# A change to a kernel

A Trainium2 kernel in raw Bass. Each change is traced through the code before it is run; then its result is given, and at the end why.

## The inputs

From the reference program:

~~~python
D_MODEL = 1024
BATCH = 1
SEQ = 256
DEPTH = 1
CHUNK = 64
EPS = 1e-6
LRU_WIDTH = D_MODEL
LRU_HEADS = 8
LRU_HEAD_DIM = LRU_WIDTH // LRU_HEADS
LRU_CONV = 4
LRU_C = 8.0
CONV_WIDTH = D_MODEL
CONV_GROUPS = 8
CONV_K = 3
N_BRANCHES = 2
IN_COLS = 2 * LRU_WIDTH + 3 * CONV_WIDTH + N_BRANCHES * D_MODEL
PEER_HEADS = 8
PEER_NKEYS = 128
PEER_N = PEER_NKEYS * PEER_NKEYS
PEER_DKEY = 256
PEER_HALF = PEER_DKEY // 2
PEER_TOPK = 16
PEER_BLOCK = 128
DEPTH_2 = 2
N_MIXERS = 4
ROPE_THETA = 500000.0
Q_BLOCK = 128
LN_EPS = 1e-5
RMS_EPS = 1e-6
MAX_POS_OFFSET = 4096
DIFF_HEADS = 8
DIFF_HEAD_DIM = 64
FOX_HEADS = 16
FOX_HEAD_DIM = 64
MLA_HEADS = 16
MLA_NOPE = 64
MLA_ROPE = 32
MLA_V = 64
MLA_Q_RANK = 384
MLA_KV_RANK = 256
MOBA_HEADS = 16
MOBA_HEAD_DIM = 64
MOBA_BLOCK = 256
MOBA_TOPK = 3
MOBA_Q_CHUNK = 32
PARTIAL_ROT = 64 // 4
D_FF = 2816
CONV_WIDTH_2 = 3
DEEPNORM_ALPHA = (2 * DEPTH_2) ** 0.25
DEEPNORM_BETA = (8 * DEPTH_2) ** -0.25
_drawn_inputs = setup_inputs
def setup_inputs(seed=0):
    out = dict(first_inputs(seed))
    for name, value in second_inputs(seed + 1).items():
        if name != "x":
            out[name + "_2"] = value
    return out
def setup_inputs(seed=0):
    import zlib
    import numpy as np
    out = dict(_drawn_inputs(seed))
    spreads = {}
    factors = {'b_a': 37.703,
     'b_x': 25.341,
     'diff_lambda_q2_2': 8.0,
     'diff_lambda_k2_2': 8.0,
     'diff_subln_g_2': 86.277,
     'ffn_conv_b_2': 8.0,
     'diff_lambda_q1_2': 64.0,
     'diff_lambda_k1_2': 8.0}
    for name, (base, spread) in spreads.items():
        noise = np.random.default_rng([zlib.crc32(name.encode()), seed]).standard_normal(out[name].shape)
        drawn = base * np.exp(spread * noise) if base else spread * noise
        out[name] = __import__('jax').numpy.asarray(drawn.astype(out[name].dtype))
    for name, factor in factors.items():
        out[name] = (out[name] * factor).astype(out[name].dtype)
    return out
~~~

## The kernel

This version passes the check below. Parts that the changes do not touch are left out, as marked.

~~~python
import math
from contextlib import ExitStack
import numpy as np
import concourse.bass as bass
from concourse import mybir
F32 = mybir.dt.float32
F32R = mybir.dt.float32r
I32 = mybir.dt.int32
U32 = mybir.dt.uint32
ALU = mybir.AluOpType
ACT = mybir.ActivationFunctionType
AX = mybir.AxisListType
SEQ, D = 256, 1024
PARTS = 128
TB = SEQ // PARTS
KC = D // PARTS
# ... lines 17 to 19 left out
HEADS, NKEYS = 8, 128
# ... lines 21 to 24 left out
SCALE = 64 ** -0.5
# ... lines 26 to 30 left out
NP = 17
IDENT, PERM, IOTA, FREQ, HSEL = 0, 128, 256, 384, 385
# ... lines 33 to 41 stand in the diff
class Chain:
    def __init__(self, eng, sem):
        self.eng, self.sem, self.base, self.n = eng, sem, 0, 0
        self.it, self.per = None, 0
    def enter(self, it, per, rounds_before=0):
        self.it, self.per = it, per
        self.start, self.first = self.base + self.n, rounds_before
# ... lines 49 to 51 left out
        self.base, self.n, self.it = self.start + rounds * self.per, 0, None
    def step(self, ins):
        ins.then_inc(self.sem, 1)
        self.n += 1
        return ins
    def wait(self):
        if self.it is None:
            self.eng.wait_ge(self.sem, self.base + self.n)
        else:
            self.eng.wait_ge(self.sem, (self.it - self.first) * self.per + (self.base + self.n))
    def link(self, ins):
        self.step(ins)
        self.wait()
# ... lines 65 to 78 left out
class Piece:
    def __init__(self, phase, k, it=0, per=0):
        assert per % RING == 0 or isinstance(it, int)
        self.n = (start_of(phase) if phase else 0) + k
        self.it, self.per = it, per
        if isinstance(it, int):
            self.n, self.it, self.per = self.n + it * per, 0, 0
    @property
    def slot(self):
        return self.n % RING
    @property
    def before(self):
        return self.n // RING if isinstance(self.it, int) else self.it * (self.per // RING) + self.n // RING
    @property
    def count(self):
        return self.n // RING + 1 if isinstance(self.it, int) else self.it * (self.per // RING) + (self.n // RING + 1)
    @property
    def held(self):
        return HELD.get(self.n) if isinstance(self.it, int) else None
    @property
    def passed_by(self):
        return sum(1 for n in HELD if n < self.n and n % RING == self.slot)
    @property
    def free(self):
        return self.before - self.passed_by
    @property
    def done(self):
        return self.count - self.passed_by
    @property
    def loads(self):
        return 16 * self.count if isinstance(self.it, int) else self.it * (16 * self.per // RING) + 16 * (self.n // RING + 1)
    def later(self, k):
        p = Piece(None, 0)
        p.n, p.it, p.per = self.n + k, self.it, self.per
# ... lines 113 to 122 stand in the diff
    return Piece(f"ffn{l}", 3 * n - 1 if n else 0, it, 12)
def piece_up(l, n, it=0):
    return Piece(f"ffn{l}", 3 * n if n else 1, it, 12)
def piece_out(l, n, it=0):
# ... lines 127 to 135 left out
def build(nc, x, w_mix, w_gate, w_out, w_query, keys, u_tab, v_tab, diff_qk, diff_v, diff_out,
# ... lines 137 to 139 left out
    with ctx:
        def sb(name, shape, dt=F32):
# ... lines 142 to 148 stand in the diff
        h_tok = sb("h_tok", [PARTS, TB * D])
        x_parts = sb("x_parts", [PARTS, 2 * KC * SEQ], F32R)
        xh, xl = x_parts[:, 0:KC * SEQ], x_parts[:, KC * SEQ:]
        yh = sb("yh", [PARTS, 2 * SEQ], F32R)
        yl = sb("yl", [PARTS, 2 * SEQ], F32R)
        consts = sb("consts", [PARTS, NCONST])
        params = sb("params", [PARTS, KC * NP])
        spare = sb("spare", [PARTS, SEQ])
        ffn_params = spare[:, 0:2 * FF_CHUNKS * 4]
        subln = sb("subln", [PARTS, PARTS])
        stats = sb("stats", [PARTS, 56])
# ... lines 160 to 183 left out
        arena = sb("arena", [PARTS, ARENA])
        ps = ctx.enter_context(nc.psum_tensor("ps", [PARTS, 8 * HALF], F32))
        def bank(b, lo=0, n=HALF):
            return ps[:, b * HALF + lo:b * HALF + lo + n]
# ... lines 188 to 195 left out
        def halves(b):
            return bank(b).rearrange("p (h t) -> p t h", h=2)
# ... lines 198 to 214 left out
        def part(lo, n):
            return arena[:, lo:lo + n]
        def at(t, start, n):
            return t[:, bass.ds(start, n)]
        def chunk_of(t, k):
# ... lines 220 to 225 stand in the diff
        perm = consts[:, PERM:PERM + PARTS]
# ... lines 227 to 236 stand in the diff
        rows = part(20992, 2 * D)
        mask = part(23040, 512)
# ... lines 239 to 245 left out
        lam_prod = part(27392, 128)
# ... lines 247 to 250 left out
        vb_sb, cv, yb, ybb, sq, inner, tg, gg = (part(mx + 256 * n, 256) for n in range(1, 9))
        tm = part(mx + 2304, 512)
# ... lines 253 to 272 stand in the diff
        o_tok = part(6144, TB * D)
        qk = [part(8192 + 512 * n, 512) for n in range(2)]
# ... lines 275 to 295 left out
        mx4, nb4, l4, rl4 = (stats[:, 14 + 4 * n:18 + 4 * n] for n in range(4))
        nlam = stats[:, 30:31]
        rl2 = stats[:, 32:34]
        lam2 = stats[:, 34:36]
        osq, ovar, orstd = (stats[:, 36 + 2 * n:38 + 2 * n] for n in range(3))
# ... lines 301 to 307 stand in the diff
            return PARTS * (t + 1)
        slot_loaded, slot_high, slot_low, slot_done = (
            [sem(f"slot_{what}{s}") for s in range(RING)] for what in ("loaded", "high", "low", "done"))
        x_loaded = [sem(f"x_loaded{b}") for b in range(TB)]
        ffn_params_loaded = sem("ffn_params_loaded")
# ... lines 313 to 319 stand in the diff
        turned_high, xc_high, merged_high, coef_high = (
            sem(n) for n in ("turned_high", "xc_high", "merged_high", "coef_high"))
# ... lines 322 to 328 left out
        pst_ready, xc_ready, vb_ready, cv_done = (sem(n) for n in ("pst_ready", "xc_ready", "vb_ready", "cv_done"))
        bb_used, sq_ready, inner_ready, tg_ready = (sem(n) for n in ("bb_used", "sq_ready", "inner_ready", "tg_ready"))
        ga_used, tm_ready, tm_used, ri_ready = (sem(n) for n in ("ga_used", "tm_ready", "tm_used", "ri_ready"))
        tt_ready, decay_ready, m_ready, root_ready = (sem(n) for n in ("tt_ready", "decay_ready", "m_ready", "root_ready"))
        merged_ready = sem("merged_ready")
# ... lines 334 to 340 stand in the diff
        for kind, own in (("diff", ("partners_loaded", "rope_done", "osq_ready", "ovar_ready", "orstd_ready")), ("fox", ("o_high",))):
            att_sems.append({n: sem(f"{kind}_{n}") for n in (
# ... lines 343 to 369 left out
        def all_pairs(eng, body, n=4, chain=None, steps=0, unrolled=False):
# ... lines 371 to 382 left out
            if chain:
# ... lines 384 to 400 stand in the diff
            with eng.Fori(0, 28) as it:
                for j in range(5, 9):
                    step(j, it)
            for j in range(NKEYS - 11, NKEYS):
                step(j, 0)
        def ffn_steps(eng, step, chain=None, steps=0):
# ... lines 407 to 417 left out
        def _(sp):
            def load(p, src, n=D):
                if not (isinstance(p.before, int) and p.before == 0):
                    sp.wait_ge(slot_low[p.slot], p.before)
                sp.dma_start(cols(raw, p, 0, n), src).then_inc(slot_loaded[p.slot], 16)
            def pick(t, i):
                return t[i] if isinstance(i, int) else t[bass.ds(i, 1)].rearrange("o p n -> (o p) n")
            def mix_round(c):
                for g in range(MIX_GROUPS):
                    if opening(c) and g == 2:
                        sp.dma_start(lambdas, lambdas_in.partition_broadcast(PARTS)).then_inc(small_loaded, 16)
                        sp.dma_start(subln[:, :], subln_in.partition_broadcast(PARTS)).then_inc(small_loaded, 16)
                    load(Piece("mix", g, c, 8), pick(w_mix[g], c))
                load(Piece("mix", 7, c, 8), pick(w_gate, c), 2 * PARTS)
            for b in range(TB):
# ... lines 433 to 442 stand in the diff
                if it == 0:
# ... lines 444 to 453 stand in the diff
                if j == NKEYS - 9:
                    sp.wait_ge(coef_low, NKEYS - 24)
                    sp.wait_ge(h_kept, 16)
                    sp.dma_start(h_back, h_saved).then_inc(h_back_loaded, 16)
                if j == NKEYS - 7:
                    sp.dma_start(rope[:, 0:SEQ].bitcast(I32), positions_in.partition_broadcast(PARTS)).then_inc(pos_loaded, 16)
                if j == NKEYS - 6:
                    sp.dma_start(mask, mask_in).then_inc(mask_loaded, 16)
                if j >= NKEYS - 2:
                    n = j - (NKEYS - 2)
                    sp.dma_start(fbias[:, 16 * n:16 * n + 16], forget_bias_in.rearrange("h o -> o h").partition_broadcast(PARTS)
# ... lines 465 to 472 stand in the diff
            outer_steps(sp, outer_step)
            def attention_weights(kind, v_src, qk_src, out_src):
                if kind == "fox":
# ... lines 476 to 478 left out
                    sp.wait_ge(slot_low[p.slot], p.before)
                    sp.dma_start(by_head[:, :, 0:16], from_head[:, :, 0:16]).then_inc(forget_loaded, 16)
                    sp.dma_start(by_head[:, :, 16:], from_head[:, :, 0:PARTS - 16]).then_inc(slot_loaded[p.slot], 16)
# ... lines 482 to 488 left out
                def partners(n):
                    s = att_sems[0]
                    sp.wait_ge(s["qk_ready"], n + 1)
# ... lines 492 to 506 left out
            def ffn_weights(l):
                def step(n, it):
                    if n < FF_CHUNKS - 1:
                        load(piece_gate(l, n + 1, it), pick(ffn_in[l], it * 8 + (2 * n + 2)))
                        load(piece_up(l, n + 1, it), pick(ffn_in[l], it * 8 + (2 * n + 3)))
                    load(piece_out(l, n, it), pick(ffn_out[l], it * 4 + n))
# ... lines 513 to 519 left out
            for n in range(2 * TB):
                sp.wait_ge(normed, 6 * 2 * TB + n + 1)
                sp.dma_start(out[:, n // 2, n % 2 * HALF:(n % 2 + 1) * HALF], h_tok[:, n * HALF:(n + 1) * HALF]).then_inc(stored, 16)
            sp.wait_ge(stored, 16 * 2 * TB)
        @block.gpsimd
        def _(pool):
            pool.memset(stats[:, :], -0.5).then_inc(pool_ready, 1)
            pool.memset(filler, 1.0).then_inc(filler_ready, 1)
            pool.memset(zeros, 0.0).then_inc(zeros_ready, 1)
# ... lines 529 to 535 left out
            second = Piece("mix", 1)
            pool.wait_ge(slot_low[0], 1)
            pool.wait_ge(slot_high[second.slot], 1)
            pool.tensor_tensor(cols(low, second), cols(raw, second), cols(high, second).bitcast(F32), ALU.subtract).then_inc(slot_low[second.slot], 1)
# ... lines 540 to 560 stand in the diff
            with pool.Fori(0, HEADS) as it:
# ... lines 562 to 566 left out
        def _(a):
            chain = Chain(a, act_steps)
            for b in range(TB):
                a.dma_start(h_tok[:, b * D + HALF:(b + 1) * D], x[:, b, HALF:D]).then_inc(x_loaded[b], 16)
# ... lines 571 to 575 left out
            def sum_squares(k, b, centred):
# ... lines 577 to 580 left out
                bias = negmean[:, b:b + 1] if centred else 0.0
                squares_of_h = tmp if k < 2 else part(0, TB * D)
                a.activation(squares_of_h[:, b * D:(b + 1) * D], h_tok[:, b * D:(b + 1) * D], ACT.Square,
                             bias=bias, accum_out=sumsq[:, b:b + 1]).then_inc(sumsq_ready, 1)
# ... lines 585 to 598 left out
            def ahead(p, n=D):
                if p.n + RING < TOTAL:
                    take_high(p.later(RING), n)
            def evacuate_turned(k, quarters, gain=None):
                for n in quarters:
# ... lines 604 to 606 left out
                    else:
                        for i in range(4):
                            c = 4 * (n % 2) + i
                            ins = a.activation(turned_part(xh, n)[:, i], bank(4 + n, i * PARTS, PARTS), ACT.Copy,
                                               scale=params[:, c * NP + gain:c * NP + gain + 1])
# ... lines 612 to 635 left out
            def mix_round(c, last=False):
# ... lines 637 to 665 left out
                a.activation(ti, bank(5, SEQ, SEQ), ACT.Tanh, scale=0.5, bias=pst[:, HBX:HBX + 1]).then_inc(ri_ready, 1)
                a.wait_ge(ri_ready, c + 1)
                a.activation(tt, tr, ACT.Tanh, scale=pst[:, SP4:SP4 + 1], bias=pst[:, SP4:SP4 + 1]).then_inc(tt_ready, 1)
                a.activation(decay, tr, ACT.Exp, scale=pst[:, NSP4:NSP4 + 1],
                             bias=pst[:, NSP4:NSP4 + 1]).then_inc(decay_ready, 1)
# ... lines 671 to 679 left out
            merged_high_part(KC - 1)
# ... lines 681 to 691 stand in the diff
                    a.wait_ge(slot_done[p.slot], p.done)
                    if it >= 1:
                        a.wait_ge(score_done, it)
# ... lines 695 to 702 stand in the diff
                    if k % OF_ROUND == 0:
# ... lines 704 to 706 left out
                        for b in range(TB):
                            ins = a.activation(sc[it % 2][:, b * HALF:(b + 1) * HALF], bank(2 * (it % 2) + b), ACT.Copy)
# ... lines 709 to 715 stand in the diff
                if 2 <= j < NKEYS - HOLD:
# ... lines 717 to 729 stand in the diff
                if j + 2 < NKEYS:
                    coef_high_part(j + 2, it)
# ... lines 732 to 735 left out
            def turned_group_high(k, g):
                a.wait_ge(turned, 4 * k + g + 1)
                a.activation(xh[:, g * HALF:(g + 1) * HALF], bank(GROUP_BANKS[g]), ACT.Copy, scale=subln_column).then_inc(turned_high, 1)
            def attention(kind, s, k_turn):
                if kind == "diff":
# ... lines 741 to 746 left out
                    a.activation(ident_r, ident, ACT.Copy).then_inc(mask_high, 1)
# ... lines 748 to 770 left out
                def exponentials(it, e):
                    a.wait_ge(s["max_ready"], it * 2 + (e + 1))
                    for m in range(4):
                        n = keys_of(m % 2)
                        src = bank(2 * e + m // 2, m % 2 * SEQ, n) if kind == "diff" else sm[:, m * SEQ:m * SEQ + n]
                        ins = a.activation(pr[:, m * SEQ:m * SEQ + n], src, ACT.Exp,
                                           scale=SCALE, bias=nb4[:, m:m + 1], accum_out=l4[:, m:m + 1])
# ... lines 778 to 783 left out
                def result_before(it, e):
                    a.wait_ge(s["orstd_ready"], it * 2 + e)
                    for t in range(TB):
                        ins = a.activation(at(o_tok, it * 256 + (t * D + e * 128 - 128), PARTS), bank(7, t * PARTS, PARTS), ACT.Copy,
                                           scale=orstd[:, t:t + 1])
# ... lines 789 to 860 left out
            def ffn(l):
# ... lines 862 to 877 left out
                def step(n, it):
                    if n + 1 < FF_CHUNKS:
                        hidden(n + 1, it, first=(opening(it) and n == 0))
                        ahead(piece_out(l, n, it))
# ... lines 882 to 896 left out
        def _(pe):
# ... lines 898 to 911 left out
            def project_in(p, dst, opens=False):
                pe.wait_ge(slot_low[p.slot], p.count)
                for k in range(KC):
                    if opens and k % 2 == 0:
                        pe.wait_ge(xT_ready, k // 2 + 1)
                    ins = products(dst, (cols(high, p, k * PARTS, PARTS), cols(low, p, k * PARTS, PARTS)),
                                   (chunk_of(xh, k), chunk_of(xl, k)), k == 0, k == KC - 1)
                ins.then_inc(slot_done[p.slot], 1)
            both = x_parts[:, :].rearrange("p (h k t) -> p h k t", h=2, k=KC)
            def project_in_halves(p, b):
                pe.wait_ge(slot_low[p.slot], p.count)
                for k in range(KC):
                    pe.matmul(bank(b).rearrange("p (h t) -> p h t", h=2), cols(high, p, k * PARTS, PARTS), both[:, :, k, :],
                              start=(k == 0), stop=False)
                    ins = pe.matmul(bank(b, 0, SEQ), cols(low, p, k * PARTS, PARTS), chunk_of(xh, k), start=False, stop=(k == KC - 1))
                ins.then_inc(slot_done[p.slot], 1)
# ... lines 928 to 1013 left out
            for it in range(ROUNDS):
                for q in range(0 if it else 2, 4):
                    if it >= 1:
                        pe.wait_ge(gelu_ready, it * OF_ROUND - 3 + q)
                    project_in(piece_query(4 * it + q), bank(4 + q, 0, SEQ))
                for k in range(it * OF_ROUND, (it + 1) * OF_ROUND):
                    if k % OF_ROUND < 4:
                        query_copied(it, k % OF_ROUND)
                    else:
                        pe.wait_ge(gelu_ready, k - 3)
                    project_in(piece_u(k), bank(4 + k % 4, 0, SEQ))
                    if k % OF_ROUND == 0:
                        if it >= 2:
                            pe.wait_ge(sc_ready, it - 1)
                        for q in range(4):
                            query_copied(it, q)
                            for t in range(TB):
                                ins = pe.matmul(bank(2 * (it % 2) + t, q * PARTS, PARTS),
# ... lines 1032 to 1044 stand in the diff
                    project_out(piece_v(j, it), *y_parts(j, NKEYS), 0, first=(j == 0))
                else:
                    project_tile(piece_v(j), 0, *y_parts(j, NKEYS), 0, first=False, last=(j == NKEYS - 1))
# ... lines 1048 to 1278 left out
                def step(n, it):
                    if n + 1 < FF_CHUNKS:
                        if not (opening(it) and n == 0):
                            pe.wait_ge(s["hid_ready"], it * 4 + n)
                        gate_and_up(n + 1, it)
                    if n < FF_CHUNKS - HOLD:
                        pe.wait_ge(s["hid_low"], it * 4 + (n + 1))
                        project_out(piece_out(l, n, it), *y_parts(n, FF_CHUNKS), 0, first=(opening(it) and n == 0))
                    elif n > FF_CHUNKS - HOLD:
                        held_out(n - 1, 0)
# ... lines 1289 to 1300 left out
        def _(v):
# ... lines 1302 to 1307 left out
            def ahead(p, n=D):
                if p.n + RING < TOTAL:
                    take_low(p.later(RING), n)
# ... lines 1311 to 1492 left out
            v.tensor_reduce(lam2, pairs, AX.X, ALU.add).then_inc(lamdot_ready, 1)
# ... lines 1494 to 1500 left out
            link(v.tensor_scalar(subln[:, :], subln[:, :], 1.0 - LAMBDA_INIT, None, ALU.mult))
            v.wait_ge(consts_loaded, 16)
# ... lines 1503 to 1510 stand in the diff
            finish(M_OUT + (KC - 1) * SEQ, KC)
# ... lines 1512 to 1531 left out
            for q in range(2):
                p = piece_query(q)
                v.wait_ge(slot_done[p.slot], p.done)
                v.tensor_reduce(tiles_of(qs[:, q * SEQ:(q + 1) * SEQ]), by_tile_and_half(4 + q).rearrange("p t h n -> p t n h"),
                                AX.X, ALU.add).then_inc(q_summed, 1)
                ahead(p)
# ... lines 1538 to 1550 stand in the diff
            def rest_of(b, q):
                return rest[:, (b * 4 + q) * PARTS:(b * 4 + q + 1) * PARTS]
# ... lines 1553 to 1556 left out
            for it in range(ROUNDS):
# ... lines 1558 to 1567 left out
                v.wait_ge(sc_ready, it + 1)
# ... lines 1569 to 1611 left out
                chain.step(ins)
                ahead(u[10])
                chain.wait()
                for m in range(4):
# ... lines 1616 to 1622 stand in the diff
                for b in range(TB):
                    ins = v.tensor_tensor(weights4[:, b], shifted[:, b], shifted[:, b, :, 0:1].to_broadcast([PARTS, 2, 16]), ALU.subtract)
# ... lines 1625 to 1627 left out
                for n, (by, op) in enumerate(((4, ALU.logical_shift_right), (15, ALU.bitwise_and))):
                    link(v.tensor_single_scalar(digit, posu, by, op))
                    link(v.tensor_copy(digitf, digit))
                    chain.step(v.tensor_tensor(eqs4, digits3.unsqueeze(3).to_broadcast([PARTS, 4, 16, 16]), iota16, ALU.is_equal))
                    ahead(u[12 + 2 * n])
                    chain.wait()
                    chain.step(v.tensor_tensor(eqs4, eqs4, idx4[:, :, n, :].unsqueeze(2).to_broadcast([PARTS, 4, 16, 16]), ALU.mult))
# ... lines 1635 to 1683 stand in the diff
                    v.wait_ge(tile_done[b], 2 + n % 2 + 1)
                    cs = slice(n * HALF, (n + 1) * HALF)
                    ins = v.tensor_tensor(h_tok[:, cs], h_back[:, cs], bank(n), ALU.add)
# ... lines 1687 to 1721 left out
            def attention(kind, s, k_turn):
# ... lines 1723 to 1804 left out
                def pair_of_diff(it, e, last=False):
                    first = opening(it) and e == 0
# ... lines 1807 to 1910 left out
                def step(n, it):
                    if n + 1 < FF_CHUNKS:
                        hidden(n + 1, it)
                        ahead(piece_out(l, n, it))
# ... lines 1915 to 1956 left out
    params = np.zeros((PARTS, KC, NP), np.float32)
# ... lines 1958 to 2008 left out
~~~

## The check

Each version is built for the chip and then run in the instruction-level simulator with its race detector on. The run must end, and the outputs must be finite and agree with the reference within bounds. A version can fail by a data race, a semaphore race, a deadlock, NaN or inf, wrong values, a read of memory that it has not written, or a refusal by the build. The simulator fills memory that was never written with NaN and refuses most reads of bytes that still belong to an earlier tile.

## Change 1, to the kernel above

~~~diff
--- before.py
+++ after.py
@@ -33,9 +33,10 @@
 NCONST = 401
 ROUNDS, OF_ROUND = 4, 16
 EARLY = ROUNDS * OF_ROUND
-SCRATCH = 44
+PAIRS, LEAD = (NKEYS - EARLY) // 2, 3
+GROUPS = PARTS // 4
 SLOTS = HEADS * 16
-ZERO_PARTS = 32
+ZERO_PARTS = 16
 HOLD = 4
 FILLERS = 10
 ARENA = 32768
@@ -113,10 +114,8 @@
         return p
 def piece_query(q):
     return Piece(f"query{q // 4}", q % 4)
-def piece_u(k, it=0):
-    return Piece(f"early{k // OF_ROUND}", k % OF_ROUND) if k < EARLY else Piece("inner", k - EARLY, it, 4)
-def block_of(k):
-    return k + SCRATCH if k < NKEYS - SCRATCH else k - (NKEYS - SCRATCH)
+def piece_u(k):
+    return Piece(f"early{k // OF_ROUND}", k % OF_ROUND) if k < EARLY else Piece("inner", k - EARLY)
 def piece_v(j, it=0):
     return Piece("outer", j, it, 4)
 def piece_gate(l, n, it=0):
@@ -142,7 +141,7 @@
             return ctx.enter_context(nc.sbuf_tensor(name, shape, dt))
         def sem(name):
             return ctx.enter_context(nc.semaphore(name))
-        routed = nc.dram_tensor("routed", (NKEYS, PARTS, SEQ), F32, kind="Internal").ap()
+        routed = nc.dram_tensor("routed", (NKEYS, PARTS, PARTS), F32, kind="Internal").ap()
         raw = sb("raw", [PARTS, RING * D])
         high = sb("high", [PARTS, RING * D], F32R)
         low = sb("low", [PARTS, RING * D], F32R)
@@ -220,6 +219,19 @@
             return t[:, k * SEQ:(k + 1) * SEQ]
         def activations_of(j, it=0):
             return at(arena, it * (4 * SEQ) + j * SEQ, SEQ)
+        def groups_until(p):
+            return min(GROUPS, max(0, (p - LEAD + 1) * GROUPS // (PAIRS - LEAD)))
+        def first_of(g):
+            return PARTS - 4 * (g + 1)
+        def scattered_group(g):
+            return bank(g % 4).rearrange("p (t j) -> p t j", t=4)
+        def group_of(g, j, j_end):
+            t = PARTS + first_of(g)
+            return arena[:, :].rearrange("p (j t) -> p j t", t=SEQ)[:, j:j_end, t:t + 4].rearrange("p j t -> p t j")
+        def pair_bank(p, t, t_end):
+            return bank(4 + p % 4).rearrange("p (b t) -> p b t", b=2)[:, :, t:t_end]
+        def pair_of(p, t, t_end):
+            return part((EARLY + 2 * p) * SEQ, 2 * SEQ).rearrange("p (b t) -> p b t", b=2)[:, :, t:t_end]
         def turned_part(t, n):
             return t[:, :].rearrange("p (c t) -> p c t", c=KC)[:, 4 * (n % 2):4 * (n % 2) + 4, n // 2 * PARTS:(n // 2 + 1) * PARTS]
         ident = consts[:, IDENT:IDENT + PARTS]
@@ -227,10 +239,15 @@
         iota = consts[:, IOTA:IOTA + PARTS]
         freq = consts[:, FREQ:FREQ + 1]
         head_sel = consts[:, HSEL:HSEL + 16]
-        slot_index = h_tok[:, 0:SEQ].bitcast(U32)
-        slot_weight = h_tok[:, SEQ:2 * SEQ]
-        u_sum = [h_tok[:, (2 + n) * SEQ:(3 + n) * SEQ] for n in range(2)]
-        routed_part = [h_tok[:, (4 + n) * SEQ:(5 + n) * SEQ] for n in range(4)]
+        slot_index = subln[:, :].bitcast(U32)
+        slot_weight, slot_i, slot_j = (h_tok[:, SEQ * n:SEQ * (n + 1)].rearrange("p (b n) -> p b n", b=TB) for n in range(3))
+        one_hot = [h_tok[:, 512 * n:512 * n + 512] for n in (1, 2)]
+        one_hot_w = [[h_tok[:, (12 + u) * PARTS:(13 + u) * PARTS] for u in range(4)],
+                     [h_tok[:, (1 + u) * PARTS:(2 + u) * PARTS] for u in range(3)] + [spare[:, PARTS:2 * PARTS]]]
+        of_i, of_j = (yh[:, PARTS * n:PARTS * (n + 1)].bitcast(F32) for n in range(2))
+        weight = spare[:, 0:PARTS]
+        minus_weight = params[:, 0:GROUPS]
+        routed_part = [h_tok[:, 0:PARTS], subln[:, :], h_tok[:, PARTS:2 * PARTS], h_tok[:, 2 * PARTS:3 * PARTS]]
         zeros = part(17408, D)
         filler = part(8192, HALF)
         tmp = part(18944, TB * D)
@@ -253,20 +270,21 @@
         tr, ti, tt, t1 = (part(mx + 2816 + 256 * n, 256) for n in range(4))
         pst = part(mx + 4096, NP)
         small = [part(mx + 4200 + 8 * n, KC) for n in range(5)]
-        keysT = part(9216, 16 * PARTS)
-        qs = part(0, 4 * SEQ)
-        sc = [part(1024 + 1024 * n, 1024) for n in range(2)]
-        rest = part(3072, 1024)
-        cand, cand2 = part(4096, 1024), part(5120, 1024)
-        eqs = part(6144, 1024)
-        top1, idxf = part(7168, 128), part(7296, 128)
-        idxu = part(7424, 128).bitcast(U32)
-        posu = part(7552, 64).bitcast(U32)
-        digit = part(7616, 64).bitcast(U32)
-        digitf = part(7680, 64)
-        best = part(7744, 64)
-        chosen = part(7808, 2 * 64)
-        expsum = part(8576, 32)
+        keysT = part(21504, 16 * PARTS)
+        tk = 23552
+        qs = part(tk, 4 * SEQ)
+        sc = [part(tk + 1024 + 1024 * n, 1024) for n in range(2)]
+        rest = part(tk + 3072, 1024)
+        cand, cand2 = part(tk + 4096, 1024), part(tk + 5120, 1024)
+        eqs = part(tk + 6144, 1024)
+        top1, idxf = part(tk + 7168, 128), part(tk + 7296, 128)
+        idxu = part(tk + 7424, 128).bitcast(U32)
+        posu = part(tk + 7552, 64).bitcast(U32)
+        digit = part(tk + 7616, 64).bitcast(U32)
+        digitf = part(tk + 7680, 64)
+        best = part(tk + 7744, 64)
+        first_place = part(tk + 7808, 32)
+        expsum = part(tk + 7840, 32)
         v_tok = part(0, TB * D)
         bias_rows = bias_parts[0:32, :]
         ones_r = yl[0:32, PARTS:2 * PARTS]
@@ -301,7 +319,7 @@
         halfpow2 = stats[:, 42:44]
         floor2 = [stats[:, 48 + 2 * n:50 + 2 * n] for n in range(2)]
         mix2 = stats[:, 52:54]
-        token = stats[:, 44:46]
+        token = stats[:, 44:45]
         sign, subln_column = stats[:, 54:55], stats[:, 55:56]
         ident_r, mask_r = yl[:, 0:PARTS], yh[:, :]
         def keys_of(t):
@@ -313,7 +331,10 @@
         consts_loaded, small_loaded, params_loaded = sem("consts_loaded"), sem("small_loaded"), sem("params_loaded")
         keys_loaded, rows_loaded, pos_loaded = sem("keys_loaded"), sem("rows_loaded"), sem("pos_loaded")
         zeros_ready, zeroed = sem("zeros_ready"), sem("zeroed")
-        scattered = [sem(f"scattered{b}") for b in range(TB)]
+        scattered, sel_turned, sel_ready = sem("scattered"), sem("sel_turned"), sem("sel_ready")
+        one_hots_ready, act_hots_ready, distance_ready = (sem(n) for n in ("one_hots_ready", "act_hots_ready", "distance_ready"))
+        group_done, group_copied, group_weighed, pair_weighed = (
+            sem(n) for n in ("group_done", "group_copied", "group_weighed", "pair_weighed"))
         routed_loaded = [sem(f"routed_loaded{n}") for n in range(4)]
         stored, bias_loaded, mask_loaded = sem("stored"), sem("bias_loaded"), sem("mask_loaded")
         h_kept, h_back_loaded = sem("h_kept"), sem("h_back_loaded")
@@ -334,7 +355,7 @@
         q_summed = sem("q_summed")
         q_ready, score_done, sc_ready, sc_used = (sem(n) for n in ("q_ready", "score_done", "sc_ready", "sc_used"))
         shifted_ready, exp_ready, chosen_ready = (sem(n) for n in ("shifted_ready", "exp_ready", "chosen_ready"))
-        u_summed, gelu_ready, coef_ready = sem("u_summed"), sem("gelu_ready"), sem("coef_ready")
+        gelu_ready, coef_ready = sem("gelu_ready"), sem("coef_ready")
         angle_ready, rope_ready, lamdot_ready, lamexp_ready = (
             sem(n) for n in ("angle_ready", "rope_ready", "lamdot_ready", "lamexp_ready"))
         att_sems = []
@@ -384,17 +405,6 @@
                 chain.leave(n - 2)
             body(n - 1, 0)
             body(n - 1, 1, last=True)
-        def inner_steps(eng, step):
-            for k in range(EARLY, EARLY + 4):
-                step(k, 0)
-            with eng.Fori(0, (NKEYS - SCRATCH - EARLY) // 4 - 1) as it:
-                for k in range(EARLY + 4, EARLY + 8):
-                    step(k, it)
-            with eng.Fori(0, SCRATCH // 4 - 1) as it:
-                for k in range(NKEYS - SCRATCH, NKEYS - SCRATCH + 4):
-                    step(k, it)
-            for k in range(NKEYS - 4, NKEYS):
-                step(k, 0)
         def outer_steps(eng, step):
             for j in range(5):
                 step(j, 0)
@@ -433,10 +443,9 @@
                 sp.dma_start(h_tok[:, b * D:b * D + HALF], x[:, b, 0:HALF]).then_inc(x_loaded[b], 16)
             sp.dma_start(params[:, :], params_in).then_inc(params_loaded, 16)
             rounds(sp, KC, mix_round)
+            sp.dma_start(keysT, keys).then_inc(keys_loaded, 16)
             for k in range(KC):
                 load(Piece("mix_out", k), w_out[k])
-            sp.wait_ge(merged_ready, KC)
-            sp.dma_start(keysT, keys).then_inc(keys_loaded, 16)
             for it in range(ROUNDS):
                 for q in range(4 * it, 4 * it + 4):
                     load(piece_query(q), w_query[q])
@@ -444,10 +453,9 @@
                     sp.wait_ge(h_ready, TB)
                     sp.dma_start(h_saved, h_tok[:, :]).then_inc(h_kept, 16)
                 for k in range(it * OF_ROUND, (it + 1) * OF_ROUND):
-                    load(piece_u(k), u_tab[block_of(k)])
-            def inner_step(k, it):
-                load(piece_u(k, it), pick(u_tab, it * 4 + block_of(k)))
-            inner_steps(sp, inner_step)
+                    load(piece_u(k), u_tab[k])
+            for k in range(EARLY, NKEYS):
+                load(piece_u(k), u_tab[k])
             def outer_step(j, it):
                 if j == NKEYS - 10:
                     sp.dma_start(ffn_params, ffn_params_in).then_inc(ffn_params_loaded, 16)
@@ -465,8 +473,10 @@
                                  ).then_inc(bias_loaded, 16)
                 load(piece_v(j, it), pick(v_tab, it * 4 + j))
                 if j == 0:
-                    for b in range(TB):
-                        sp.wait_ge(scattered[b], 16 * SLOTS)
+                    sp.wait_ge(sel_turned, 1)
+                    sp.wait_ge(scattered, 16 * SLOTS)
+                if j == 2:
+                    sp.wait_ge(group_done, GROUPS)
                 if j >= 4:
                     sp.wait_ge(coef_ready, it * 4 + (j - 3))
                 sp.dma_start(routed_part[j % 4], pick(routed, it * 4 + j)).then_inc(routed_loaded[j % 4], 16)
@@ -540,21 +550,21 @@
             cleared = routed.rearrange("j i t -> (j i t)").rearrange("(n p m) -> n p m", n=ZERO_PARTS, p=PARTS)
             pool.wait_ge(zeros_ready, 1)
             for c in range(KC):
+                pool.wait_ge(xc_ready, c + 1)
+                pool.dma_start(cleared[2 * c], zeros).then_inc(zeroed, 16)
                 pool.wait_ge(merged_ready, c + 1)
-                for n in range(c * ZERO_PARTS // KC, (c + 1) * ZERO_PARTS // KC):
-                    pool.dma_start(cleared[n], zeros).then_inc(zeroed, 16)
+                pool.dma_start(cleared[2 * c + 1], zeros).then_inc(zeroed, 16)
             inverse_roots(1, 2)
             entries = routed.rearrange("j i t -> (j i t)").unsqueeze(1)
             pool.wait_ge(zeroed, 16 * ZERO_PARTS)
             for h in range(HEADS):
                 if h % 2 == 0:
                     pool.wait_ge(chosen_ready, h // 2 + 1)
-                for b in range(TB):
-                    if h >= 1:
-                        pool.wait_ge(scattered[b], 16 * 16 * h)
-                    for n in range(b * SLOTS + 16 * h, b * SLOTS + 16 * h + 16):
-                        pool.indirect_dma_start(entries, bass.IndirectOffsetOnAxis(ap=slot_index[:, n:n + 1], axis=0),
-                                                slot_weight[:, n:n + 1], None, compute_op=ALU.add).then_inc(scattered[b], 16)
+                if h >= 1:
+                    pool.wait_ge(scattered, 16 * 16 * h)
+                for n in range(16 * h, 16 * h + 16):
+                    pool.indirect_dma_start(entries, bass.IndirectOffsetOnAxis(ap=slot_index[:, n:n + 1], axis=0),
+                                            slot_weight[:, 0, n:n + 1], None, compute_op=ALU.add).then_inc(scattered, 16)
             inverse_roots(2, 3)
             pool.memset(ones256, 1.0).then_inc(pool_ready, 1)
             s = att_sems[0]
@@ -681,11 +691,10 @@
             for c in range(2, KC - 2):
                 ahead(Piece("mix_out", c))
             norm(1, 1, [piece_query(2), piece_query(3)], False, G2)
-            slot_weight3 = slot_weight.rearrange("p (b n) -> p b n", b=TB)
             def gelu_early(k):
                 p = piece_u(k)
                 a.wait_ge(slot_done[p.slot], p.done)
-                a.activation(activations_of(block_of(k)), bank(4 + k % 4, 0, SEQ), ACT.Gelu_apprx_tanh).then_inc(gelu_ready, 1)
+                a.activation(activations_of(k), bank(4 + k % 4, 0, SEQ), ACT.Gelu_apprx_tanh).then_inc(gelu_ready, 1)
             for it in range(ROUNDS):
                 for q in range(4):
                     p = piece_query(4 * it + q)
@@ -695,8 +704,6 @@
                     if it >= 1 or q >= 2:
                         a.activation(qs[:, q * SEQ:(q + 1) * SEQ], bank(4 + q, 0, SEQ), ACT.Copy).then_inc(q_ready, 1)
                     ahead(p)
-                if it == 1:
-                    a.wait_ge(zeroed, 16 * ZERO_PARTS)
                 for k in range(it * OF_ROUND, (it + 1) * OF_ROUND):
                     ahead(piece_u(k))
                     gelu_early(k)
@@ -709,7 +716,7 @@
                         ins.then_inc(sc_ready, 1)
                     if k % OF_ROUND == OF_ROUND - 2:
                         a.wait_ge(shifted_ready, it + 1)
-                        w = slot_weight3[:, :, 32 * it:32 * it + 32]
+                        w = slot_weight[:, :, 32 * it:32 * it + 32]
                         a.activation(w, w, ACT.Exp).then_inc(exp_ready, 1)
             def coef_high_part(j, it=0):
                 a.wait_ge(coef_ready, it * 4 + (j + 1))
@@ -717,13 +724,47 @@
                     p = piece_v(j - 2, it)
                     a.wait_ge(slot_done[p.slot], p.done)
                 a.activation(y_parts(j, NKEYS)[0], activations_of(j, it), ACT.Copy).then_inc(coef_high, 1)
-            def inner_step(k, it):
-                ahead(piece_u(k, it))
-                a.wait_ge(u_summed, it * 4 + (k - EARLY + 1))
-                a.activation(activations_of(block_of(k), it), u_sum[k % 2], ACT.Gelu_apprx_tanh).then_inc(gelu_ready, 1)
-                if k in (NKEYS - 2, NKEYS - 1):
-                    coef_high_part(k - (NKEYS - 2))
-            inner_steps(a, inner_step)
+            def distance(g):
+                t = first_of(g) + 3
+                a.activation(one_hot_w[g % 2][3], iota, ACT.Abs, scale=-1.0, bias=of_j[:, t:t + 1]).then_inc(distance_ready, 1)
+            def act_hot(g):
+                t = first_of(g) + 3
+                a.wait_ge(distance_ready, g + 1)
+                a.activation(one_hot_w[g % 2][3], one_hot_w[g % 2][3], ACT.Relu,
+                             scale=minus_weight[:, t // 4:t // 4 + 1], bias=weight[:, t:t + 1]).then_inc(act_hots_ready, 1)
+            a.wait_ge(zeroed, 16 * ZERO_PARTS)
+            for p in range(PAIRS):
+                first, second = piece_u(EARLY + 2 * p), piece_u(EARLY + 2 * p + 1)
+                ahead(first)
+                t = SEQ - 4 * groups_until(p)
+                a.wait_ge(slot_done[second.slot], second.done)
+                ins = a.activation(pair_of(p, 0, t), pair_bank(p, 0, t), ACT.Gelu_apprx_tanh)
+                if t < SEQ:
+                    ins = a.activation(pair_bank(p, t, SEQ), pair_bank(p, t, SEQ), ACT.Gelu_apprx_tanh)
+                ins.then_inc(gelu_ready, 1)
+                if p == PAIRS - 1:
+                    coef_high_part(0)
+                ahead(second)
+                if p == LEAD - 2:
+                    a.wait_ge(sel_turned, 1)
+                    a.activation(yh[:, 0:2 * PARTS], bank(0, PARTS, 2 * PARTS), ACT.Copy).then_inc(sel_ready, 1)
+                    a.activation(weight, bank(0, 0, PARTS), ACT.Copy).then_inc(sel_ready, 1)
+                    a.activation(minus_weight, bank(0, 0, PARTS).rearrange("p (n u) -> p n u", u=4)[:, :, 3], ACT.Copy, scale=-1.0
+                                 ).then_inc(sel_ready, 1)
+                    a.wait_ge(sel_ready, 3)
+                    distance(0)
+                    distance(1)
+                    act_hot(0)
+                    act_hot(1)
+                for g in range(groups_until(p), groups_until(p + 1)):
+                    a.wait_ge(group_done, g + 1)
+                    if g + 2 < GROUPS:
+                        distance(g + 2)
+                    j = EARLY + 2 * (p + 1)
+                    a.activation(group_of(g, j, NKEYS), scattered_group(g)[:, :, j:], ACT.Copy).then_inc(group_copied, 1)
+                    if g + 2 < GROUPS:
+                        act_hot(g + 2)
+            coef_high_part(1)
             def outer_step(j, it):
                 if j == NKEYS - 4:
                     load_rows(0, 1)
@@ -1032,13 +1073,30 @@
                                                 qs[:, q * SEQ + t * PARTS:q * SEQ + (t + 1) * PARTS],
                                                 keysT[:, (4 * it + q) * PARTS:(4 * it + q + 1) * PARTS], start=True, stop=True)
                         ins.then_inc(score_done, 1)
-            def inner_step(k, it):
-                if k < EARLY + 4:
-                    pe.wait_ge(gelu_ready, k - 3)
-                else:
-                    pe.wait_ge(u_summed, it * 4 + (k - EARLY - 3))
-                project_in_halves(piece_u(k, it), 4 + k % 4)
-            inner_steps(pe, inner_step)
+            for p in range(PAIRS):
+                if p == LEAD - 1:
+                    pe.wait_ge(sc_ready, ROUNDS - 1)
+                    pe.wait_ge(chosen_ready, ROUNDS)
+                    for n, chosen in enumerate((slot_weight, slot_i, slot_j)):
+                        ins = pe.transpose(bank(0, n * PARTS, PARTS), chosen[:, 1], ident)
+                    ins.then_inc(sel_turned, 1)
+                pe.wait_ge(gelu_ready, EARLY + p - 3)
+                if p >= 4:
+                    weighed = sum(1 for n in range(p - 3) if groups_until(n))
+                    if weighed:
+                        pe.wait_ge(pair_weighed, weighed)
+                for half in range(2):
+                    project_in(piece_u(EARLY + 2 * p + half), bank(4 + p % 4, half * SEQ, SEQ))
+                for g in range(groups_until(p), groups_until(p + 1)):
+                    pe.wait_ge(one_hots_ready, g + 1)
+                    pe.wait_ge(act_hots_ready, g + 1)
+                    if g >= 4:
+                        pe.wait_ge(group_weighed, g - 3)
+                        pe.wait_ge(group_copied, g - 3)
+                    for u in range(4):
+                        ins = pe.matmul(bank(g % 4, u * PARTS, PARTS), one_hot[g % 2][:, u * PARTS:(u + 1) * PARTS],
+                                        one_hot_w[g % 2][u], start=True, stop=True)
+                    ins.then_inc(group_done, 1)
             def outer_step(j, it):
                 pe.wait_ge(coef_low, it * 4 + (j + 1))
                 if j < NKEYS - HOLD:
@@ -1503,8 +1561,7 @@
             link(v.tensor_tensor(lam_prod, subln[:, :], ident, ALU.mult))
             link(v.tensor_reduce(subln_column, lam_prod, AX.X, ALU.add))
             link(v.tensor_tensor(lam_prod, iota, ident, ALU.mult))
-            link(v.tensor_reduce(token[:, 0:1], lam_prod, AX.X, ALU.add))
-            v.tensor_scalar(token[:, 1:2], token[:, 0:1], float(PARTS), None, ALU.add)
+            v.tensor_reduce(token, lam_prod, AX.X, ALU.add)
             mix_round(KC - 1, last=True)
             for c in range(2):
                 ahead(Piece("mix_out", c))
@@ -1538,13 +1595,11 @@
             top4 = top1.rearrange("p (m h k) -> p m h k", m=4, h=2)
             idx4 = idxf.rearrange("p (m h k) -> p m h k", m=4, h=2)
             best4 = best.rearrange("p (m k) -> p m k", m=4)
-            places4 = chosen.rearrange("p (n m k) -> p n m k", n=2, m=4)
             candidates = cand.rearrange("p (m a b) -> p m a b", m=4, a=16)
             eqs4 = eqs.rearrange("p (m k a) -> p m k a", m=4, k=16)
             digits3 = digitf.rearrange("p (m k) -> p m k", m=4)
             iota16 = iota[:, 0:16].unsqueeze(1).unsqueeze(1).to_broadcast([PARTS, 4, 16, 16])
-            weights3 = slot_weight.rearrange("p (b n) -> p b n", b=TB)
-            index3 = slot_index.rearrange("p (b n) -> p b n", b=TB)
+            by_place = eqs.rearrange("p (b n a) -> p b n a", b=TB, a=16)
             tiles = [(b, q) for b in range(TB) for q in range(4)]
             def places(t, b, q, n):
                 return t[:, (b * 4 + q) * 16 + 8 * n:(b * 4 + q) * 16 + 8 * n + 8]
@@ -1616,7 +1671,7 @@
                     ins = v.max_index(best_of(posu, m, 1), best_of(best, m, 1), of_pair(cand2, m))
                 chain.step(ins)
                 heads = slice(32 * it, 32 * it + 32)
-                weights4 = weights3[:, :, heads].rearrange("p b (h k) -> p b h k", h=2)
+                weights4 = slot_weight[:, :, heads].rearrange("p b (h k) -> p b h k", h=2)
                 shifted = best.rearrange("p (b h k) -> p b h k", b=TB, h=2)
                 if it == 0:
                     v.wait_ge(h_kept, 16)
@@ -1635,49 +1690,67 @@
                     if n == 0:
                         ahead(u[13])
                     chain.wait()
-                    chain.step(v.tensor_reduce(places4[:, n], eqs4, AX.X, ALU.add))
+                    chain.step(v.tensor_reduce((slot_i, slot_j)[n][:, :, heads], by_place, AX.X, ALU.add))
                 chain.wait()
-                for b in range(TB):
-                    first, second = (chosen[:, 64 * n + 32 * b:64 * n + 32 * b + 32] for n in range(2))
-                    ins = v.tensor_scalar(first, first, 2.0 * PARTS, token[:, b:b + 1], ALU.mult, ALU.add)
-                chain.step(ins)
+                chain.step(v.tensor_scalar(first_place, slot_i[:, 0, heads], float(PARTS), token, ALU.mult, ALU.add))
                 v.wait_ge(exp_ready, it + 1)
                 sums = expsum[:, 0:4]
                 link(v.tensor_reduce(sums.rearrange("p (b h) -> p b h", b=TB), weights4, AX.X, ALU.add))
                 link(v.reciprocal(sums, sums))
+                v.scalar_tensor_tensor(out=slot_index[:, heads], in0=slot_j[:, 0, heads], scalar=float(PARTS * PARTS), in1=first_place,
+                                       op0=ALU.mult, op1=ALU.add)
                 for b in range(TB):
-                    first, second = (chosen[:, 64 * n + 32 * b:64 * n + 32 * b + 32] for n in range(2))
-                    v.scalar_tensor_tensor(out=index3[:, b, heads], in0=second, scalar=2.0 * PARTS * PARTS, in1=first, op0=ALU.mult, op1=ALU.add)
                     ins = v.tensor_tensor(weights4[:, b], weights4[:, b], sums[:, 2 * b:2 * b + 2].unsqueeze(2).to_broadcast([PARTS, 2, 16]), ALU.mult)
                 ins.then_inc(chosen_ready, 1)
                 ahead(u[15])
             def weigh(j, it=0):
                 v.wait_ge(routed_loaded[j % 4], it * 16 + 16 * (j // 4 + 1))
-                a = activations_of(j, it)
+                a = at(arena, it * (4 * SEQ) + j * SEQ, PARTS)
                 v.tensor_tensor(a, a, routed_part[j % 4], ALU.mult).then_inc(coef_ready, 1)
             def coef_low_part(j, it=0):
                 v.wait_ge(coef_high, it * 4 + (j + 1))
                 y_high, y_low = y_parts(j, NKEYS)
                 low_of(y_low, activations_of(j, it), y_high).then_inc(coef_low, 1)
-            def inner_step(k, it):
-                p = piece_u(k, it)
-                v.wait_ge(slot_done[p.slot], p.done)
-                v.wait_ge(gelu_ready, it * 4 + (k - 1))
-                v.tensor_reduce(u_sum[k % 2], halves(4 + k % 4), AX.X, ALU.add).then_inc(u_summed, 1)
-                if k in (NKEYS - 2, NKEYS - 1):
-                    coef_low_part(k - (NKEYS - 2))
-                ahead(p)
-                if k in (NKEYS - 4, NKEYS - 3, NKEYS - 2):
-                    weigh(k - (NKEYS - 4))
-            inner_steps(v, inner_step)
-            v.wait_ge(gelu_ready, NKEYS)
+            iota4 = iota.unsqueeze(1).to_broadcast([PARTS, 4, PARTS])
+            def one_hots(g):
+                t = first_of(g)
+                v.tensor_tensor(one_hot[g % 2].rearrange("p (t i) -> p t i", t=4),
+                                of_i[:, t:t + 4].unsqueeze(2).to_broadcast([PARTS, 4, PARTS]), iota4, ALU.is_equal)
+                for u in range(3):
+                    ins = v.tensor_scalar(one_hot_w[g % 2][u], iota, of_j[:, t + u:t + u + 1],
+                                          weight[:, t + u:t + u + 1], ALU.is_equal, ALU.mult)
+                ins.then_inc(one_hots_ready, 1)
+            for p in range(PAIRS):
+                if p == LEAD - 1:
+                    v.wait_ge(sel_ready, 2)
+                    one_hots(0)
+                    one_hots(1)
+                ahead(piece_u(EARLY + 2 * p))
+                v.wait_ge(gelu_ready, EARLY + p + 1)
+                if p == PAIRS - 1:
+                    weigh(0)
+                t = SEQ - 4 * groups_until(p)
+                if t < SEQ:
+                    v.tensor_tensor(pair_of(p, t, SEQ), pair_of(p, t, SEQ), pair_bank(p, t, SEQ), ALU.mult).then_inc(pair_weighed, 1)
+                if p == PAIRS - 1:
+                    weigh(1)
+                    coef_low_part(0)
+                ahead(piece_u(EARLY + 2 * p + 1))
+                for g in range(groups_until(p), groups_until(p + 1)):
+                    v.wait_ge(group_done, g + 1)
+                    if g + 2 < GROUPS:
+                        one_hots(g + 2)
+                    j = EARLY + 2 * (p + 1)
+                    v.tensor_tensor(group_of(g, 0, j), group_of(g, 0, j), scattered_group(g)[:, :, 0:j], ALU.mult).then_inc(group_weighed, 1)
+            weigh(2)
+            coef_low_part(1)
             def outer_step(j, it):
                 if j + 2 < NKEYS:
                     coef_low_part(j + 2, it)
+                if j + 3 < NKEYS:
+                    weigh(j + 3, it)
                 if j < NKEYS - 2:
                     ahead(piece_v(j, it))
-                if j + 3 < NKEYS:
-                    weigh(j + 3, it)
             outer_steps(v, outer_step)
             def add_experts(b):
                 for n in (2 * b, 2 * b + 1):
~~~

### Trace

1. Hunks in order.
- Constants: SCRATCH goes; PAIRS = (128-64)//2 = 32, LEAD = 3, GROUPS = 32; ZERO_PARTS 32 to 16.
- `piece_u` loses its loop index; `routed` halves to 128 tokens.
- New views of arena and PSUM: `group_of`, `pair_of`, `scattered_group` (banks 0-3), `pair_bank` (banks 4-7).
- Slot tensors, one-hots and `routed_part` are re-laid in `h_tok`, `subln`, `spare`, `yh`, `params`.
- `keysT` moves to 21504; top-k scratch to 23552..31424.
- `token` narrows; semaphores change; `inner_steps` goes.
- sync: early `keysT` load, natural `u_tab` order, new waits at j = 0 and 2.
- pool: two clears per chunk, scatter for the first 128 tokens only.
- scalar, tensor, vector: a pair loop with groups replaces the inner steps; `weigh` covers 128 tokens and moves before `ahead`.

2. Clearing. `routed` holds 128·128·128 = 2097152 elements; as (n p m) with n = 16, p = 128, m = 1024, matching `zeros` of width D. Eight chunks by two DMAs give 16, and `16 * ZERO_PARTS` matches. `zeros` (17408..18432) becomes activations 68..71, first overwritten in the pair loop, after `a.wait_ge(zeroed, 16 * ZERO_PARTS)`.

3. Scatter. Index = slot_j·16384 + slot_i·128 + token, matching (j, i, t), below 2^21 and so exact. Within a head the 16 places of one token are distinct, and between heads `pool.wait_ge(scattered, 16 * 16 * h)` waits for all issued increments. That answers the Trainium skill's DMA page warning about an accumulating DMA beside another access of the same bytes. `first_place` is read after two `link` calls wait.

4. Aliases in `h_tok`. slot_weight 0:256, slot_i 256:512, slot_j 512:768. The first write, in round 0, follows `v.wait_ge(h_kept, 16)`. one_hot[0] is 512:1024, over slot_j; one_hot_w[1][0..2] is 128:512, over slot_weight[:,1] and slot_i. Could they overwrite before the transposes? `one_hots(0)` follows sel_ready 2, which follows sel_turned. Half 0 of slot_weight and slot_index (in `subln`) feed the scatter; routed_part[0] and [1] land there after `sp.wait_ge(scattered, 16 * SLOTS)`. routed_part[2] and [3] (128:384) overlay one_hot_w[1], and j = 2 first waits `group_done` 32. `subln` was already reduced into `subln_column`.

5. `yh`, `spare`, `params`. The transposes put weight, i, j at bank 0 columns 0, 128, 256; the copy from column 128 puts of_i at yh 0:128 and of_j at 128:256. Rounding to F32R leaves integers below 128 intact. `ffn_params` enters `spare` at j = 118, long after the groups. `coef_high_part(0)` may reuse yh at p = 31, after coef_ready 1, hence after the last `one_hots`. `params[:, 0:32]` is overwritten after norm G2, which the scalar queue issued earlier; later readers, if any, stand in left-out lines.

6. Arena. Early activations 0..63 fill 0..16384, clear of the scratch. Pair 10 starts at 21504 (keysT) and pair 14 at 23552 (qs); group copies reach them sooner. The scalar queue waits sel_turned at p = 1, and the tensor queue issued those transposes after `chosen_ready` 4 and after its last score matmuls, so both regions are dead by then. The new `keysT` load no longer waits for merged_ready. Whether 21504..23552 overlaps mix scratch depends on `mx` and M_OUT, whose values are left out.

7. Group counts. groups_until(2) = 0, (3) = 32//29 = 1, (4) = 2, (17) = 15·32//29 = 16, (31) = 32, (32) = 32 by the cap. So p = 2 runs group 0 and p = 30 runs the last; p = 31 runs none. Group g covers tokens 252-4g..255-4g. Group 0, at p = 2: vector multiplies j 0..69, scalar copies routing into j 70..127. Pair 3 has t = 252: scalar writes gelu for tokens 0..251 to the arena and 252..255 back to PSUM, then vector multiplies the stored routing by PSUM. Every (j, t) is weighted once. Its one PSUM input is legal.

8. First trips and deadlock. Tensor at p = 2 waits chosen_ready 4; vector reaches it without the pair loop, and u[15] is taken next. Scalar at p = 1 finishes pair 1, then waits sel_turned. The loop-side ring lead printed uses earlier pieces' `ahead`; piece 68 was started by vector at p = 0 if RING is 4, the largest size `assert per % RING == 0` allows beside per = 4. Vector at p = 2 waits sel_ready 2, which scalar gives before its own p = 2. Group 0 then needs one_hots 1 and act_hots 1, both already issued. No cycle.

9. PSUM reuse. Tensor at p waits gelu_ready 64+p-3, meaning pair p-4 (or early k = 60+p) is finished. For p = 7, `weighed` counts n = 3 only, so pair_weighed 1; vector gives its first one at p = 3. Group g ≥ 4 waits group_weighed and group_copied g-3. Groups 0..3: bank 0 is read out before act_hots 1; banks 2 and 3 held the round-3 scores, and vector passed sc_ready 4 before chosen_ready 4. Single matmuls with start do not accumulate across columns.

10. Is one bank met by two engines at once? After `group_done` g+1, vector reads `scattered_group(g)[:, :, 0:j]` and scalar reads `[:, :, j:]` of the same bank, with no order between them. The Trainium skill's PSUM page says read against read on one bank × quadrant collides on silicon. As data the two are reads of disjoint columns, with no write involved; whether the detector counts read pairs is not shown. This stays open as the main risk.

11. One-hots on scalar. Abs(of_j - iota), then Relu(w - w·d): w at d = 0, exactly 0 at d = 1 by one fused rounding, negative and clipped beyond. minus_weight column t//4 = 31-g matches `[:, :, 3]`. Same-engine order is held by sel_ready 3 and distance_ready. Buffers refill after `group_done`. Softmax weights are non-negative.

12. Tail. Vector at p = 31: weigh(0), pair 31, weigh(1), coef_low_part(0). Scalar gives coef_high 1 after coef_ready 1. Then weigh(2), and coef_low_part(1) waits coef_high 2. Sync at j = 2 waits group_done 32, reached at tensor p = 30, whose pieces 124 and 125 were loaded before any piece_v. In the outer loop `weigh(j+3)` needs routed j+3; sync needs coef_ready j and the low of v(j-1), both earlier. No cycle.

13. Weighing. Counts, tokens and aliases agree. The riskiest new access to data is the one-hots over the slot tensors, closed by `v.wait_ge(sel_ready, 2)`. The unordered double read of a group bank and the unseen `mx` remain as possible races. The forecast is a pass, with a data race as the alternative.

Verdict before the run: it passes the check (chance of passing: 69 in 100).

### Result

The version failed with a data race.

~~~text
PsumBankConflict: PSUM bank conflict (core 0): DVE READ(ps) and the earlier Activation READ(ps) both use PSUM bank 0, partitions 0-31, and nothing orders them: the earlier instruction is Activation instruction #386 and engine DVE is only synchronized with Activation instructions through #384.
Prior Instruction I-2286 : ACT Activation out=[dt.float32@arena_set+18172:[[32768, 128], [1, 4], [256, 58]]] in=[dt.float32@ps_set+70:[[4096, 128], [128, 4], [1, 58]], 0, 1, 0] func=ActivationFunctionType.Copy  update:S[group_copied]++1
Current Instruction I-12602 : DVE TensorTensor out=[dt.float32@arena_set+252:[[32768, 128], [1, 4], [256, 70]]] in=[dt.float32@arena_set+252:[[32768, 128], [1, 4], [256, 70]], dt.float32@ps_set:[[4096, 128], [128, 4], [1, 70]]] op=AluOpType.mult  update:S[group_weighed]++1
~~~

## Trying a fix

Step 10 found it: Activation I-2286 (`group_copied`, #386) and DVE I-12602 (`group_weighed`) both read bank 0 for group 0, with DVE ordered only through #384. Vector must wait for the group's copy; placed after `one_hots(g + 2)`, the wait holds back no refill.

~~~diff
--- before.py
+++ after.py
@@ -1742,4 +1742,5 @@
                         one_hots(g + 2)
                     j = EARLY + 2 * (p + 1)
+                    v.wait_ge(group_copied, g + 1)
                     v.tensor_tensor(group_of(g, 0, j), group_of(g, 0, j), scattered_group(g)[:, :, 0:j], ALU.mult).then_inc(group_weighed, 1)
             weigh(2)
~~~

Scalar increments `group_copied` once per group, so count g + 1 orders the multiply after that group's copy in every bank. The copy needs `group_done` but no `group_weighed` of its own group, and `one_hots(g + 2)` still comes first, so no cycle appears. In the pair banks Vector's multiply is already ordered after Scalar's Gelu by `gelu_ready`. What remains is a second fault later on, such as a left-out reader of the overwritten `params` columns. Chance of passing: 85 in 100.

The patched version passed the check.

The run confirms that one wait clears the reported conflict and that the check finds no other; the patched version was not run on a chip. The patch cures the fault and gives up the overlap of the two reads. "the wait holds back no refill" is false: `one_hots(g + 2)` precedes it, but `one_hots(g + 3)` comes behind it in Vector's queue. The wait stands in the group loop, so banks 1 to 3 are mended too.

## Why change 1 failed

The deciding rule is in the Trainium skill's PSUM page: no two of TensorE, ScalarE and VectorE may use one bank × quadrant at once, "reads against reads included".

Before the change `inner_step` kept the engines apart: Vector alone read the bank, through `halves(4 + k % 4)`, and Scalar's Gelu read `u_sum[k % 2]` in SBUF.

A chip would be harmed where the reads overlap: the page reports error 1004 and mostly wrong data for colliding readers.

The trace in hindsight. Step 10 found the exact pair and cited the page, then left it open: "As data the two are reads of disjoint columns, with no write involved; whether the detector counts read pairs is not shown." The error was to leave the pair open and still forecast a pass. The check runs with the race detector on, and the same page says that reads of disjoint columns of one bank × quadrant collide too. The printed code showed no wait between the two readers. Step 13 should have ranked the pair first, not called it one of two "possible races" beside an unseen `mx`.

Step 8's "if RING is 4" is a condition, and its bound is right: `piece_v` passes a `per` of 4 with a symbolic index, so `assert per % RING == 0` makes RING a divisor of 4, though which one is not printed.

To carry over. When a change lets two of TensorE, ScalarE and VectorE access one PSUM bank in the same 32-partition quadrant, at the same bytes or at disjoint columns and even if both only read, look for a wait or a chain of waits that orders one access after the other; a shared wait on the producing matmul orders neither of two readers against the other.
